# A change to a kernel

A Trainium2 kernel in Tile. Each change is traced through the code before it is run; then its result is given, and at the end why.

## The inputs

From the reference program:

~~~python
D_MODEL = 1024
BATCH = 1
SEQ = 256
DEPTH = 2
CONV_WIDTH = D_MODEL // 2
CONV_HEADS = 8
CONV_K = 3
POOL_WIDTH = D_MODEL // 2
POOL_WINDOWS = (2, 4, 8, 16)
POOL_GROUPS = len(POOL_WINDOWS)
POOL_GROUP_DIM = POOL_WIDTH // POOL_GROUPS
MIX_WIDTH = CONV_WIDTH + POOL_WIDTH
IN_COLS = 4 * CONV_WIDTH + 2 * POOL_WIDTH
NORM_EPS = 1e-6
N_MIXERS = 4
HEAD_DIM = 64
Q_BLOCK = 128
D_FF = 2816
EPS = 1e-6
NEG = -1e30
FORCE = 1e9
NSA_HQ = 16
NSA_HKV = 4
CMP_BLOCK = 32
CMP_STRIDE = 16
CMP_HIDDEN = 256
SEL_BLOCK = 64
SEL_TOPK = 16
NSA_WINDOW = 512
NSA_IN = NSA_HQ * HEAD_DIM + 6 * NSA_HKV * HEAD_DIM + 3 * NSA_HQ
DIFF_H = 8
DIFF_IN = 3 * DIFF_H * 2 * HEAD_DIM
GDN_H = 8
GDN_DK = 128
GDN_DV = 128
GDN_CONV = 4
GDN_CHUNK = 64
GDN_QKV = GDN_H * (2 * GDN_DK + GDN_DV)
GDN_IN = GDN_QKV + 2 * GDN_H + GDN_H * GDN_DV
SWA_HQ = 16
SWA_HKV = 4
SWA_WINDOW = 128
SWA_IN = (SWA_HQ + 2 * SWA_HKV) * HEAD_DIM
f32 = jnp.float32
_drawn_inputs = setup_inputs
def setup_inputs(seed=0):
    out = dict(first_inputs(seed))
    for name, value in second_inputs(seed + 1).items():
        if name != "x":
            out[name + "_2"] = value
    return out
def setup_inputs(seed=0):
    import zlib
    import numpy as np
    out = dict(_drawn_inputs(seed))
    spreads = {}
    factors = {'g_post': 2.785,
     'ffn1_norm_2': 5.364,
     'mix_norm_2': 3.338,
     'ffn2_norm_2': 6.351,
     'nsa_q_norm_2': 8.0,
     'nsa_k_norm_2': 8.0,
     'nsa_cmp_pos_2': 8.0,
     'diff_q_norm_2': 5.885,
     'diff_k_norm_2': 7.162,
     'diff_subln_2': 7.621}
    for name, (base, spread) in spreads.items():
        noise = np.random.default_rng([zlib.crc32(name.encode()), seed]).standard_normal(out[name].shape)
        drawn = base * np.exp(spread * noise) if base else spread * noise
        out[name] = __import__('jax').numpy.asarray(drawn.astype(out[name].dtype))
    for name, factor in factors.items():
        out[name] = (out[name] * factor).astype(out[name].dtype)
    return out
~~~

## The kernel

This version passes the check below. Parts that the changes do not touch are left out, as marked.

~~~python
import math
from contextlib import ExitStack
import numpy as np
import concourse.bass as bass
import concourse.tile as tile
from concourse import mybir
from concourse._compat import with_exitstack
F32 = mybir.dt.float32
F32R = mybir.dt.float32r
I32 = mybir.dt.int32
AF = mybir.ActivationFunctionType
ALU = mybir.AluOpType
AX = mybir.AxisListType
T = 256
# ... lines 15 to 17 left out
NFF = DFF // 128
EPS = 1e-6
NEG = -1e30
CLAMP = -1e29
WIN = (2, 4, 8, 16)
NCMP = 15
CB = 32
NSLOPE = [2.0 ** (-8.0 * i / 16) for i in range(1, 17)]
DSLOPE = [2.0 ** (-8.0 * i / 8) for i in range(1, 9)]
LAM_INIT = 0.8 - 0.6 * math.exp(-0.3)
RING_RAW, RING_HI, RING_LO = 4, 3, 3
# ... lines 29 to 34 stand in the diff
          ("win", 10): [(1, 0, 1)], ("wout", 0): [(1, 1, 0)], ("wout", 1): [(1, 2, 0)], ("wout", 2): [(1, 3, 0)],
          ("gap", 0): [(1, 4, 1), (1, 5, 1), (1, 6, 1), (1, 7, 1)]}
ADA_PE = [(l, j) for v in ADA_AT.values() for l, j, pe in v if pe]
URG = 300
RS_A, RS_B, RS_C = 0.3755206278511626, -3.334403276049452, 4.9973733441164345
class Layout:
    def __init__(self):
        self.cols = {}
        self.n = 0
    def add(self, name, n):
        self.cols[name] = (self.n, n)
        self.n += n
CL = Layout()
for _n, _w in (("ident", 128), ("ones", 128), ("nbias", 384),
               ("cbias", 30), ("valid", 2), ("invalid", 2), ("corr", 64), ("nsl", 32), ("nsl4", 32), ("invs", 16), ("invd", 32)):
    CL.add(_n, _w)
PL = Layout()
for _n, _w in (("g_pre", 16), ("b_ada", 48), ("g_post", 16), ("ccol", 8), ("w_conv", 24), ("pool_scale", 8),
               ("ffn1", 16), ("mix", 16), ("ffn2", 16), ("kn0", 1), ("kn12", 2), ("qn", 1), ("dqn", 1), ("dkn", 1), ("subln", 1), ("pos", 32),
# ... lines 54 to 56 left out
def weave(prep, post):
    hi, lo = prep
    n, m = len(lo), len(post)
    out = list(hi)
    i = j = 0
    while i < n or j < m:
        if j < m and (i >= n or j * n <= i * m):
            out.append(post[j])
            j += 1
        else:
            out.append(lo[i])
            i += 1
    return out
class Stream:
    def __init__(self, nc, pool):
        self.nc, self.pool = nc, pool
        self.src, self.raw, self.hl, self.done = [], [], [], []
# ... lines 74 to 76 left out
    def add(self, ap, cols, split=True):
        self.src.append((ap, cols, split))
        self.raw.append(None)
        self.hl.append(None)
        self.done.append(False)
        return len(self.src) - 1
    def pump(self):
        while self.nd < len(self.src) and (self.nd < RING_RAW or self.done[self.nd - RING_RAW]):
            i = self.nd
            ap, cols, _ = self.src[i]
            t = self.pool.tile([128, CW], F32, tag="raw", name=f"raw{i}", bufs=RING_RAW)
# ... lines 88 to 90 left out
            for dst, a in self.sides.get(i, ()):
# ... lines 92 to 95 left out
    def ahead(self, i, n):
        while n and i + 1 < len(self.src):
            i += 1
            n -= self.src[i][2]
        return i
    def prep(self, upto):
        nc = self.nc
        hi, lo = [], []
        while self.npd <= min(upto, len(self.src) - 1):
# ... lines 105 to 109 left out
            def alloc(i=i):
                h = self.pool.tile([128, CW], F32R, tag="hi", name=f"hi{i}", bufs=RING_HI)
                l = self.pool.tile([128, CW], F32R, tag="lo", name=f"lo{i}", bufs=RING_LO)
                self.hl[i] = (h, l)
            npiece = 2 if cols >= 512 else 1
            w = cols // npiece
            for p in range(npiece):
                def fh(i=i, p=p, w=w, alloc=alloc):
                    if p == 0:
                        alloc()
                    sl = slice(p * w, (p + 1) * w)
# ... lines 121 to 131 left out
def body(ctx: ExitStack, tc, d, out, stop=99):
    nc = tc.nc
    V, A, PE = nc.vector, nc.scalar, nc.tensor
    sb = ctx.enter_context(tc.tile_pool(name="sb", bufs=1))
    ps = ctx.enter_context(tc.tile_pool(name="ps", bufs=1, space=bass.MemoryType.PSUM))
    st = Stream(nc, sb)
    def mm(o, lhsT, rhs, start, stop):
        PE.matmul(o, lhsT, rhs, start=start, stop=stop, skip_group_check=True)
    def mm3(o, wh, wl, ah, al, start, stop):
        mm(o, wh, ah, start, False)
        mm(o, wh, al, False, False)
        mm(o, wl, ah, False, stop)
    def t512(name, dt=F32):
        return sb.tile([128, 512], dt, tag="t512", name=name, bufs=8)
    def t256(name):
        return sb.tile([128, 256], F32, tag="t256", name=name, bufs=4)
    def tiny(name, n):
        return sb.tile([128, 64], F32, tag="tiny", name=name, bufs=12)[:, :n]
    def pmm(name):
        return ps.tile([128, 512], F32, tag="mm", name=name, bufs=4)
    def p_s(name):
        return ps.tile([128, 512], F32, tag="s", name=name, bufs=2)
    def p_pt(name):
        return ps.tile([128, 512], F32, tag="pt", name=name, bufs=1)
    def p_o(name):
        return ps.tile([128, 512], F32, tag="o", name=name, bufs=1)
    cst = sb.tile([128, CL.n], F32, name="cst")
    par = sb.tile([128, PL.n], F32, name="par")
    x = sb.tile([128, KD, T], F32, name="x")
    xh = sb.tile([128, KD, T], F32R, name="xh")
    xl = sb.tile([128, KD, T], F32R, name="xl")
    S2 = sb.tile([128, 512], F32, name="S2")
    rB = sb.tile([128, T], F32, name="rB")
    def C(name):
        o, n = CL.cols[name]
        return cst[:, o:o + n]
    def P(name):
        o, n = PL.cols[name]
        return par[:, o:o + n]
    regA = sb.tile([128, NFF * T], F32, tag="regA", name="regA0")
# ... lines 172 to 175 left out
    regB = sb.tile([128, NFF * T], F32R, tag="regB", name="regB0")
    yh, yl = regB[:, 0:2048], regB[:, 2048:4096]
    crow = [t512("crow") for i in range(2)]
# ... lines 179 to 184 left out
    sid = {}
    def add(key, ap, cols, split=True):
        sid[key] = st.add(ap, cols, split)
# ... lines 188 to 190 left out
    for nm, lo, hi in (("win", NKM, 12), ("wout", 0, 4), ("gap", 0, 1)):
        for j in range(lo, hi):
            if nm != "gap":
                add((nm, 0, j), d[nm][0, j], 2048)
# ... lines 195 to 197 left out
            for l, i, pe in ADA_AT.get((nm, j), ()):
# ... lines 199 to 205 left out
    def add_ffn(n):
        for j in range(NFF):
            add(("fin", n, j), d["fin"][n, j], 2048)
        for j in range(4):
            for q, (k0, k1) in enumerate(FK):
# ... lines 211 to 213 left out
    for nm in ("kc", "vc"):
        add((nm,), d["n_" + nm], 2048)
    for nm in ("nk", "w1", "nq0", "w1b", "nv", "gt", "nq1"):
        if nm[:2] == "w1":
            o = 2 * (nm == "w1b")
            for i in range(o, o + 2):
                add(("w1", i), d["n_w1"][i], 2048, False)
        elif nm == "gt":
            add(("gt",), d["n_gt"], 8 * 128)
        else:
            for i in range(2):
                add((nm, i), d[nm][i], 2048)
    for i in range(4):
# ... lines 227 to 237 stand in the diff
    st.sides[sid["wk", 1]] = [(cst[:, NC0:], d["cst"][:, NC0:])]
    st.sides[sid["wk", 3]] = [(par[:, NP0:], d["par"][:, NP0:])]
    st.sides[sid["wk", 5]] = [(wpool, d["wpool"])]
    st.pump()
    state = {"pend": [], "done": False}
    LA = 2
    def run(quanta, pre=(), bg=()):
        for f in pre:
            f()
        n, m, e = len(quanta), len(bg), 0
        for i, q in enumerate(quanta):
# ... lines 249 to 260 left out
    def in_order(on):
        if on:
            state["man"] = tc.manual_schedule(engines=MAN)
            state["man"].__enter__()
        elif state.get("man"):
            state.pop("man").__exit__(None, None, None)
    def step(key, quanta, post, pre=(), extra_bg=(), keep=False):
        i = sid[key] if key is not None else None
        preps = st.prep(st.ahead(i, LA)) if i is not None else ([], [])
        pend = list(state["pend"])
        extra_bg = [urgent(f) for f in extra_bg]
        run(quanta, pre, weave(preps, pend + list(extra_bg)))
        state["pend"] = list(post)
    def pair_quanta(pt, key, ah, al, ks, koff=0, first=True, last=True, order="j", per=4):
        seq = []
        if order == "j":
            seq = [(j, k) for j in range(2) for k in ks]
        else:
            seq = [(j, k) for k in ks for j in range(2)]
        out = []
        for a in range(0, len(seq), per):
            def f(a=a):
                h, l = st.hl[sid[key]]
                for n in range(a, min(a + per, len(seq))):
                    j, k = seq[n]
                    w = slice(k * 256 + j * 128, k * 256 + (j + 1) * 128)
                    if order == "j":
                        s_ = first and k == ks[0]
                    else:
                        s_ = first and n == 0
                    mm3(pt[:, j * 256:(j + 1) * 256], h[:, w], l[:, w], ah(k + koff), al(k + koff),
                        s_, last and k == ks[-1])
            out.append(f)
# ... lines 294 to 296 left out
    def rsqrt(y, v, scratch):
        a, b = scratch
        V.tensor_scalar(y.bitcast(I32), v.bitcast(I32), -0.5, float(0x5F3759DF), op0=ALU.mult, op1=ALU.add)
        V.tensor_tensor(a, y, y, op=ALU.mult)
        V.tensor_tensor(b, a, v, op=ALU.mult)
        V.scalar_tensor_tensor(a, b, RS_B, b, op0=ALU.add, op1=ALU.mult)
        V.scalar_tensor_tensor(y, a, RS_C, y, op0=ALU.add, op1=ALU.mult)
        V.tensor_tensor(a, y, y, op=ALU.mult)
        V.scalar_tensor_tensor(b, a, -0.5 * RS_A ** 3, v, op0=ALU.mult, op1=ALU.mult)
        V.scalar_tensor_tensor(y, b, 1.5 * RS_A, y, op0=ALU.add, op1=ALU.mult)
    tok = {}
    def stats(halves, given=None):
        cell = {"p": given}
        def a():
            p = p_s("ssq")
            n = 0
            for t_ in range(2):
                for hf in range(halves):
                    mm(p[:, t_:t_ + 1], S2[:, hf * 256 + t_ * 128:hf * 256 + (t_ + 1) * 128], C("ones")[:, 0:1],
# ... lines 316 to 318 left out
        def b():
            v = tiny("vx", 2)
            V.tensor_scalar(v, cell["p"][:, 0:2], 1.0 / D, EPS, op0=ALU.mult, op1=ALU.add)
            y = tiny("rx", 2)
# ... lines 323 to 325 left out
                V.tensor_scalar(dg[:, t_ * 128:(t_ + 1) * 128], C("ident"), y[:, t_:t_ + 1], None, op0=ALU.mult)
# ... lines 327 to 342 left out
    def squares(j):
        def c():
# ... lines 345 to 347 left out
            else:
                sq = t512("sq")
# ... lines 350 to 357 left out
    G1 = sb.tile([128, 2, 8], F32, name="G1")
# ... lines 359 to 377 left out
        def f():
            r = st.raw[sid["ada", l, j]]
            for i in range(2):
                V.tensor_tensor_reduce(out=scr, in0=r[:, i * 1024:(i + 1) * 1024], in1=cact, scale=1.0, scalar=0.0,
                                       op0=ALU.mult, op1=ALU.add, accum_out=mod[:, l, 2 * j + i:2 * j + i + 1])
            st.finish(sid["ada", l, j])
            ada_fin(l, j, mod[:, l, 2 * j:2 * j + 2])
        return f
    def make_h(l, k):
        def f():
            t_ = t256("hx")
            V.scalar_tensor_tensor(t_, x[:, k, :], G1[:, l, k:k + 1], rB, op0=ALU.mult, op1=ALU.mult)
            A.activation(xh[:, k, :], t_, AF.Identity, bias=SH[:, l, k:k + 1])
            V.scalar_tensor_tensor(xl[:, k, :], t_, SH[:, l, k:k + 1], xh[:, k, :].bitcast(F32),
                                   op0=ALU.add, op1=ALU.subtract)
        return f
    pp = [sb.tile([128, 384], F32, name=f"pp{i}", tag="P", bufs=5)[:, 0:16 + T] for i in range(2)]
# ... lines 395 to 402 left out
    def post_pool(pt, l, g):
        cell = {}
        def a():
# ... lines 406 to 413 left out
            s_ = 1
# ... lines 415 to 436 left out
    def post_uc(pt, l, j):
# ... lines 438 to 441 left out
        def b():
            w = P("w_conv")[:, (l * 4 + j) * 3:(l * 4 + j) * 3 + 3]
            c1, c2, c3 = t256("c1"), t256("c2"), sb.tile([128, 384], F32, tag="PT", name="cv", bufs=3)[:, 0:256]
# ... lines 445 to 461 left out
    def post_y(pv, half):
        def a():
            if half == 0:
                ycell["ss"] = tiny("ssy", 4)
            for t_ in range(2):
                q = 2 * half + t_
                sq = t512("sq")
# ... lines 469 to 477 left out
    def norm_y():
        ss, v = ycell["ss"], ycell["v"]
# ... lines 480 to 483 left out
        for t_ in range(2):
            V.tensor_scalar(dg[:, t_ * 128:(t_ + 1) * 128], C("ident"), y[:, t_:t_ + 1], None, op0=ALU.mult)
# ... lines 486 to 498 left out
    def sq_pe(j):
        def a():
            sq = t512("sq")
# ... lines 502 to 509 left out
    def y_quanta(pv, l, m):
        half, part = m % 2, 1 - m // 2
        seq = [(t_, i) for t_ in range(2) for i in range(4)]
        if m < 3:
            seq = [(t_, i) for i in range(4) for t_ in range(2)]
        out_ = []
        for a0 in range(0, 8, 2):
            def f(a0=a0):
                h, lo = st.hl[sid["wout", l, m]]
                for t_, i in seq[a0:a0 + 2]:
                    k = part * 4 + i
                    tsl = slice(k * 256 + t_ * 128, k * 256 + (t_ + 1) * 128)
                    w = slice(i * 512, (i + 1) * 512)
                    mm(pv[t_], yh[:, tsl], h[:, w], k == 4, False)
                    mm(pv[t_], yl[:, tsl], h[:, w], False, False)
                    mm(pv[t_], yh[:, tsl], lo[:, w], False, k == 3)
# ... lines 526 to 529 left out
        def f():
            r = st.raw[sid["ada", l, j]]
            p = cell["p"] = bank("ad")
            for k in range(8):
                g = k % 3
                mm(p[g * 32:(g + 1) * 32, 0:256], cst_c[:, k, :], r[:, k * 256:(k + 1) * 256], k < 3, k > 4)
            t_ = cell["t"] = t256("adr")
            A.copy(t_[0:96], p[0:96, 0:256])
            st.finish(sid["ada", l, j])
# ... lines 539 to 562 left out
            def f(i=i):
                h, l = st.hl[sid["wk", k]]
                for j in range(2):
                    w = slice(i * 256 + j * 128, i * 256 + (j + 1) * 128)
                    mm3(kpt[i][:, j * 256:(j + 1) * 256], h[:, w], l[:, w], X_H(k), X_L(k), k == 0 and j == 0, k == 7)
# ... lines 568 to 573 left out
    for l in range(2):
# ... lines 575 to 590 left out
        for j in range(NKM if l == 0 else 0, 12):
            key = ("win", l, j)
# ... lines 593 to 631 left out
    def boundary():
        pend = state["pend"]
        cut = len(pend) - 3
        state["pend"] = []
        return pend[:cut], pend[cut:]
# ... lines 637 to 700 left out
        for t_ in range(2):
# ... lines 702 to 709 left out
    def tok_quanta(pv, key, half, ahead=False):
        seq = [(t_, i) for t_ in range(2) for i in range(4)]
# ... lines 712 to 715 left out
            def f(a0=a0):
                h, l = st.hl[sid[key]]
                for t_, i in seq[a0:a0 + 2]:
                    k = half * 4 + i
                    tsl = slice(t_ * 128, (t_ + 1) * 128)
                    w = slice(i * 512, (i + 1) * 512)
                    mm(pv[t_], xh[:, k, tsl], h[:, w], k == 0, False)
                    mm(pv[t_], xl[:, k, tsl], h[:, w], False, False)
                    mm(pv[t_], xh[:, k, tsl], l[:, w], False, k == 7)
# ... lines 725 to 746 left out
            def f():
                p = p_pt(nm + "T")
                for j in range(2):
                    for t_ in range(2):
                        PE.transpose(p[:, j * 256 + t_ * 128:j * 256 + (t_ + 1) * 128],
                                     cell["qn"][t_][:, (2 * n + j) * 128:(2 * n + j + 1) * 128], C("ident"))
                dst[n](p)
            return f
        return [a, b, c, e(0), e(1)]
    def tr_unit(u, eng=None):
        def f():
            p = p_pt("PT")
            for i in range(3):
                PE.transpose(p[:, i * 128:(i + 1) * 128], u["s"][:, i * 128:(i + 1) * 128], C("ident"))
            s_ = sb.tile([128, 384], F32, tag="PT", name="PTs", bufs=3)
            A.copy(s_, p[:, 0:384])
            u["pt"] = s_
        return f
    def pipeline(units, lag_x=1, lag_t=2, lag_v=3):
        n = len(units)
        slots = []
        for s_ in range(n + lag_v):
# ... lines 769 to 779 left out
    def post_res(pt, j, gnext):
        def a():
            xx = x[:, 2 * j:2 * j + 2, :].rearrange("p k t -> p (k t)")
            V.tensor_tensor(xx, pt, xx, op=ALU.add)
        return [a] + post_x(j, gnext)
    def out_proj(key, oh, ol, gnext, plan, rest):
        O_H = lambda k: oh[:, k * 256:(k + 1) * 256]
        O_L = lambda k: ol[:, k * 256:(k + 1) * 256]
        pts = [pmm(f"op{i}") for i in range(3)]
        pq = lambda i, ks, first, last, per=4: pair_quanta(pts[i], (key, i), O_H, O_L, ks, first=first, last=last,
                                                           order="k", per=per)
        pend = list(state["pend"])
        state["pend"] = []
        for n, (ks, bg) in enumerate(plan):
            qs = [q for i in range(3) for q in pq(i, ks, n == 0, False, 2)]
# ... lines 795 to 802 left out
        pt = pmm("op3")
        step((key, 3), pair_quanta(pt, (key, 3), O_H, O_L, range(8), order="j"), post_res(pt, 3, gnext))
        state["pend"] = state["pend"] + stats(2)
    def nsa():
        ra = sb.tile([128, NFF * T], F32, tag="regA", name="nsaA")
        rb = sb.tile([128, NFF * T], F32R, tag="regB", name="nsaB")
        oh, ol = rb[:, 0:2048], rb[:, 2048:4096]
# ... lines 810 to 812 left out
        vv = ra[:, 4104:5128]
# ... lines 814 to 822 left out
        def init():
# ... lines 824 to 830 left out
        def post_c(pt, pi):
            def a():
                rv = rB[:, None, :]
                lo = c2[pi][0:64].rearrange("p (a b) t -> p a b t", b=2)
                hi = c2[pi][64:128].rearrange("p (a b) t -> p a b t", b=2)
# ... lines 836 to 888 left out
        def ktilde_a():
# ... lines 890 to 892 left out
            kk = sb.tile([128, 128], F32, tag="ge", name="kk", bufs=3)
            V.tensor_copy(kk[:, 0:60], p[:, 0:60])
            sq = sb.tile([128, 128], F32, tag="ge", name="ksq", bufs=3)
# ... lines 896 to 903 left out
        def ktilde_b():
# ... lines 905 to 909 left out
            for n_ in range(2):
                pa = slice(n_ * 64, n_ * 64 + 64)
                hd = lambda t_: t_[pa].rearrange("p (i n c) -> p n i c", i=2, n=2)[:, n_]
                V.scalar_tensor_tensor(ksel[pa, :, 0:15], hd(cell["kk"]), gk0[pa], hd(y), op0=ALU.mult, op1=ALU.mult)
        pre, late = boundary()
        pt = pmm("kc")
        step(("kc",), pair_quanta(pt, ("kc",), X_H, X_L, range(8), order="k"), late + [init] + post_c(pt, 0), pre=pre)
        pt = pmm("vc")
        step(("vc",), pair_quanta(pt, ("vc",), X_H, X_L, range(8)), post_c(pt, 1) + [fill_kcp(0), fill_kcp(1)])
        def k_dst(b):
            def f(p):
                o = ksel[:, :, 16:272] if b == 0 else kwin
                A.activation(o, two(p), AF.Copy, scale=gq[:, b:b + 1])
# ... lines 923 to 925 left out
        def group(key, post, ahead=False, bg0=(), bg1=()):
            pv = [pmm(key + "0"), pmm(key + "1")]
            step((key, 0), tok_quanta(pv, (key, 0), 0, ahead), [], extra_bg=bg0)
            step((key, 1), tok_quanta(pv, (key, 1), 1), post(pv), extra_bg=bg1)
        def post_v(pv):
            def f():
                for t_ in range(2):
                    A.activation(vv[:, t_ * 512:(t_ + 1) * 512], pv[t_], AF.Copy, scale=tok["r"][:, t_:t_ + 1])
            return [f]
# ... lines 935 to 958 left out
        obank = {}
        def gate_view(g, b):
            return gts.rearrange("p (t kv g b) -> p t kv g b", t=2, kv=4, g=4)[:, :, :, g, b]
        def cmp_units(g):
            u = {}
            def b(us):
                s_ = sb.tile([128, 128], F32, tag="ge", name="sc", bufs=3)[:, 0:120].rearrange(
# ... lines 966 to 969 left out
            def b1():
                s8 = u["s8"]
                mx = tiny("cmx", 8)
# ... lines 973 to 978 left out
            def b2():
# ... lines 980 to 984 left out
                rc = tiny("crc", 8)
# ... lines 986 to 991 left out
            def c():
# ... lines 993 to 995 left out
                s_ = sb.tile([128, 384], F32, tag="PT", name="PCs", bufs=3)
# ... lines 997 to 1002 left out
        def pair_unit(g, i, b, cmp_b):
            us = [{}, {}]
            slopes = [NSLOPE[(2 * i + n) * 4 + g] for n in range(2)]
            W = (slice(0, 128), slice(128, 384))
            c0 = 16 if b == 0 else 0
            WS = ((0, 128 + c0), (128 + c0, 384 + 2 * c0))
            kk = ksel if b == 0 else kwin
            qo = i * 256
            def S():
                for u in us:
                    u["p"] = p_s("S")
                for t_, (s0, s1) in enumerate(WS):
                    for n, u in enumerate(us):
                        pa = slice(n * 64, n * 64 + 64)
                        mm(u["p"][:, s0:s1], qhat[g][pa, qo + t_ * 128:qo + (t_ + 1) * 128],
                           kk[pa, i, 0:s1 - s0], True, True)
            def M():
                mx = tiny("mx", 4)
                nb = C("nbias")
# ... lines 1022 to 1028 left out
                for n, u in enumerate(us):
                    u["s"] = sb.tile([128, 384], F32, tag="P", name="P", bufs=5)
                    for t_, w in enumerate(W):
                        ws = slice(WS[t_][0] + c0, WS[t_][1])
                        V.tensor_tensor_reduce(out=u["s"][:, w], in0=u["p"][:, ws], in1=nb[:, w], scale=1.0,
                                               scalar=-3e38, op0=ALU.add, op1=ALU.max,
                                               accum_out=mx[:, 2 * n + t_:2 * n + t_ + 1])
                nm_ = tiny("nm", 4)
# ... lines 1037 to 1039 left out
            def X():
                l = tiny("l", 4)
                for n, u in enumerate(us):
                    for t_, w in enumerate(W):
                        q = 2 * n + t_
                        A.activation(u["s"][:, w], u["s"][:, w], AF.Exp, bias=us[0]["nm"][:, q:q + 1],
                                     scale=slopes[n], accum_out=l[:, q:q + 1])
                us[0]["l"] = l
            def G():
                rc = tiny("rc", 4)
                V.reciprocal(rc, us[0]["l"])
                rv = rc.rearrange("p (n t) -> p n t", n=2)
                gv = gts.rearrange("p (t kv g b) -> p kv t g b", t=2, kv=4, g=4)[:, 2 * i:2 * i + 2, :, g, 1 + b]
                V.tensor_tensor(rv, rv, gv, op=ALU.mult)
                for n, u in enumerate(us):
                    for t_, w in enumerate(W):
                        V.tensor_scalar(u["s"][:, w], u["s"][:, w], rc[:, 2 * n + t_:2 * n + t_ + 1], None, op0=ALU.mult)
            def Tr():
                for u in us:
                    tr_unit(u)()
            def Av():
                if i == 0 and b == 0:
                    obank[g] = p_o("O")
                o = obank[g]
                vo = b * 256 + i * 128
                for kb in range(2):
                    for n, u in enumerate(us):
                        mm(o[n * 64:(n + 1) * 64, i * 256 + kb * 128:(i + 1) * 256],
                           vv[:, kb * 512 + vo + n * 64:kb * 512 + vo + (n + 1) * 64],
                           u["pt"][:, 0:256] if kb == 0 else u["pt"][:, 256:384],
                           i == 0 and b == 0 and kb == 0, kb == 1)
            return {"S": S, "M": M, "X": X, "G": G, "T": Tr, "V": Av}
        def evac(g):
            def f():
                w = slice(g * 512, (g + 1) * 512)
                A.copy(oh[:, w], obank[g])
                V.tensor_tensor(ol[:, w], obank[g], oh[:, w].bitcast(F32), op=ALU.subtract)
# ... lines 1077 to 1079 left out
        slots = pipeline(units, 1, 1, 2)
        seq = {g: [] for g in range(4)}
        mark = {}
        for s_, sl in enumerate(slots):
            g, r = s_ // 4, s_ % 4
            lst = seq[min(g, 3)]
            lst += sl
            if g < 4 and r == 1:
                lst.append(cmps[g][1])
            elif g < 4 and r == 2:
                lst += [cmps[g][2], cmps[g][3]]
            if r == 1 and g >= 1:
                lst += [cmps[g - 1][4], evac(g - 1)]
                mark.setdefault(g, len(lst))
        group("nq1", lambda pv: norm_tok(pv, C("invs")[:, 8:16], [q_dst(2), q_dst(3)], "nq1"),
              bg0=seq[0][:len(seq[0]) // 2], bg1=seq[0][len(seq[0]) // 2:])
        pend_, state["pend"] = state["pend"], []
        run([], (), weave(([], pend_), seq[1]))
        cut = mark[3]
        out_proj("no", oh, ol, P("ffn2")[:, 0:8],
                 [([0, 1], seq[2]), ([2, 3], seq[3][:cut]), ([4, 5], seq[3][cut:])], [6, 7])
# ... lines 1101 to 1103 left out
    ffn(1, P("ffn1")[:, 8:16])
    if stop == 4:
        return dump()
    ffn(2, P("mix")[:, 8:16])
    if stop == 5:
        return dump()
    def diff():
        ra = sb.tile([128, NFF * T], F32, tag="regA", name="difA")
        rb = sb.tile([128, NFF * T], F32R, tag="regB", name="difB")
        oh, ol = rb[:, 0:2048], rb[:, 2048:4096]
        vv = ra[:, 0:2048]
        hat = [ra[:, 2048 + (g % 3) * 1024:2048 + (g % 3 + 1) * 1024] for g in range(4)]
        gk = sb.tile([128, 1], F32, name="gk")
        nlam = sb.tile([128, 1], F32, name="nlam")
        gsub = sb.tile([128, 1], F32, name="gsub")
        def init():
            V.tensor_scalar(gk, P("dkn"), P("dqn"), 0.125, op0=ALU.mult, op1=ALU.mult)
            lm = P("lam").rearrange("p (a b c) -> p a b c", a=2, b=2)
            pr = t256("lamp")[:, 0:128].rearrange("p (a c) -> p a c", a=2)
            V.tensor_tensor(pr, lm[:, :, 0], lm[:, :, 1], op=ALU.mult)
            ls = tiny("ls", 2)
            V.tensor_reduce(ls, pr, axis=AX.X, op=ALU.add)
            A.activation(ls, ls, AF.Exp)
# ... lines 1127 to 1251 stand in the diff
    return np.asarray(v, np.float32).reshape(-1, 128).T
def _pack(w, cols):
    k = w.shape[0] // 128
    w = w[:, np.asarray(cols).reshape(-1)].reshape(k, 128, -1, 256)
    return np.ascontiguousarray(w.transpose(2, 1, 0, 3)).reshape(-1, 128, k * 256)
def _pack_rows(w, width):
    k = w.shape[0] // 128
    per = 2048 // width
    w = w.reshape(k // per, per, 128, width).transpose(0, 2, 1, 3)
    return np.ascontiguousarray(w).reshape(k // per, 128, per * width)
def _consts():
    c = {}
    c["ident"] = np.eye(128)
# ... lines 1265 to 1271 left out
    iv[:, 0:4] = np.repeat(1.0 / np.array(DSLOPE), 2).reshape(4, 4)
    c["invd"] = np.tile(iv.reshape(-1), (128, 1))
    nb = np.zeros((128, 384))
    for t0, c0, n in ((0, 0, 128), (128, 128, 256)):
        dist = (p[:, None] + t0) - np.arange(n)[None, :]
        nb[:, c0:c0 + n] = np.where(dist >= 0, -dist, NEG)
    c["nbias"] = nb
# ... lines 1279 to 1286 left out
def _layout(inp):
    f = lambda n: np.asarray(inp[n], np.float32)
    r = {}
    r["x"] = np.ascontiguousarray(f("x")[0].T.reshape(8, 128, T).transpose(1, 0, 2))
# ... lines 1291 to 1293 left out
    p["ccol"] = f("c").reshape(8, 128).T
# ... lines 1295 to 1297 left out
    p["w_conv"] = np.concatenate([w.T.reshape(4, 128, 3).transpose(1, 0, 2).reshape(128, 12) for w in f("w_conv")], 1)
    p["pool_scale"] = np.concatenate([_tiles(v) for v in f("pool_scale")], 1)
    for k, n in (("ffn1", "ffn1_norm_2"), ("mix", "mix_norm_2"), ("ffn2", "ffn2_norm_2")):
# ... lines 1301 to 1322 left out
    for j in range(4):
        cols.append(np.concatenate([blk(j * 128), blk(1024 + j * 128)]))
        cols.append(np.concatenate([blk(512 + j * 128), blk(1536 + j * 128)]))
    r["win"] = np.stack([_pack(w, cols) for w in f("w_in")])
    seq4 = [np.arange(j * 256, (j + 1) * 256) for j in range(4)]
    wk = f("w_in")[0][:, np.concatenate(cols[:NKM])]
    r["wk"] = np.ascontiguousarray(wk.reshape(8, 128, NKM * 256).transpose(1, 0, 2))
    r["wout"] = np.stack([np.stack([_pack_rows(w[r0:r0 + 512, h0:h0 + 512], 512)[0] for r0 in (512, 0) for h0 in (0, 512)])
# ... lines 1331 to 1334 left out
    r["fin"] = np.stack([_pack(fi[n % 2][n // 2], fcols) for n in range(4)])
    r["fout"] = np.stack([_pack(fo[n % 2][n // 2], seq4) for n in range(4)])
    w = f("nsa_w_in_2")[0]
    for nm, o in (("kc", 1024), ("vc", 1280)):
        r["n_" + nm] = _pack(w, [np.arange(o, o + 256)])[0]
    r["nv"] = _pack_rows(np.concatenate([w[:, 1792:2048], w[:, 2304:2560]], 1), 512)
    r["nk"] = _pack_rows(np.concatenate([w[:, 1536:1792], w[:, 2048:2304]], 1), 512)
    gt = np.zeros((8, 128, 128), np.float32)
    gt[:, :, 0:48] = w[:, 2560:2608].reshape(8, 128, 48)
    r["n_gt"] = np.ascontiguousarray(gt.transpose(1, 0, 2)).reshape(128, 1024)
    hcols = [np.concatenate([np.arange((kv * 4 + g) * 64, (kv * 4 + g + 1) * 64) for kv in range(4)]) for g in range(4)]
    for i in range(2):
        r[f"nq{i}"] = _pack_rows(w[:, np.concatenate(hcols[2 * i:2 * i + 2])], 512)
    w1 = f("nsa_cmp_w1_2")[0]
    w1 = [_pack_rows(w1[i], 256) for i in range(2)]
    r["n_w1"] = np.stack([w1[i % 2][i // 2] for i in range(4)])
    r["n_out"] = _pack(f("nsa_w_out_2")[0][np.concatenate(hcols)], seq4)
    w = f("diff_w_in_2")[0]
    r["d_v"] = np.concatenate([_pack_rows(w[:, 2048 + i * 512:2048 + (i + 1) * 512], 512) for i in range(2)])
# ... lines 1354 to 1360 stand in the diff
    import concourse.tile as _tile
    from concourse.bass_utils import run_bass_kernel_spmd as _run
    nc = _bacc.Bacc("TRN2", target_bir_lowering=False, num_devices=1)
    arrays, d = {}, {}
    for name, a in _layout(inputs).items():
        key = f"in_{name}_dram"
        arrays[key] = a
        d[name] = nc.dram_tensor(key, a.shape, mybir.dt.from_np(a.dtype), kind="ExternalInput").ap()
    out = nc.dram_tensor("out_0_dram", (128, KD, T), F32, kind="ExternalOutput").ap()
    with _tile.TileContext(nc) as tc:
        body(tc, d, out)
    r = _run(nc, [arrays], core_ids=[0])
    o = r.results[0]["out_0_dram"]
    return np.ascontiguousarray(o.transpose(1, 0, 2).reshape(D, T).T)[None]
~~~

## The check

Each version is built for the chip and then run in the instruction-level simulator with its race detector on. The run must end, and the outputs must be finite and agree with the reference within bounds. A version can fail by a data race, a semaphore race, a deadlock, NaN or inf, wrong values, a read of memory that it has not written, or a refusal by the build. The simulator fills memory that was never written with NaN and refuses most reads of bytes that still belong to an earlier tile. Tile gives a tile its slot at its first write; tiles of one tag take their slots in the order in which the code first writes them, while other ready work may be reordered; a deadlock over slots is found when the kernel is built.

## Change 1, to the kernel above

~~~diff
--- before.py
+++ after.py
@@ -29,6 +29,11 @@
 CW = 2048
 NKM = 6
 GAP_WIN = 2
+DORD = (("dqk", 0), ("dv", 0), ("dqk", 1), ("dqk", 2), ("dqk", 3), ("dv", 1))
+DSEQ = ("S0", "M0", "S1", "X0", "M1", "G0", "X1", "T0", "V0", "G1", "T1", "V1", "N1", "N2", "N3", "O")
+DOFF = {"norm": (0, 1, 2, 4, 5), "S0": 6, "M0": 6, "S1": 7, "X0": 7, "M1": 7, "G0": 8, "X1": 8, "T0": 9, "G1": 9, "V0": 10,
+        "T1": 10, "V1": 11, "N1": 11, "N2": 12, "N3": 12, "O": 14}
+DSHIFT = (0, 0, 6, 3)
 ET = mybir.EngineType
 MAN = {ET.PE, ET.DVE, ET.Activation}
 ADA_AT = {("win", 6): [(0, 8, 1)], ("win", 7): [(0, 9, 1)], ("win", 8): [(0, 10, 1)], ("win", 9): [(0, 11, 1)],
@@ -227,11 +232,12 @@
         add(("no", i), d["n_out"][i], 2048)
     add_ffn(1)
     add_ffn(2)
-    for i in range(4):
-        add(("dv", i), d["d_v"][i], 2048)
-    for g in range(4):
+    for nm, g in DORD:
         for i in range(2):
-            add(("dqk", g, i), d["d_qk"][g, i], 2048)
+            if nm == "dv":
+                add(("dv", 2 * g + i), d["d_v"][2 * g + i], 2048)
+            else:
+                add(("dqk", g, i), d["d_qk"][g, i], 2048)
     for i in range(4):
         add(("do", i), d["d_out"][i], 2048)
     add_ffn(3)
@@ -1127,125 +1133,194 @@
             V.tensor_tensor(nlam, ls[:, 1:2], ls[:, 0:1], op=ALU.subtract)
             V.tensor_scalar(nlam, nlam, -LAM_INIT, None, op0=ALU.add)
             V.tensor_scalar(gsub, P("subln"), 1.0 - LAM_INIT, None, op0=ALU.mult)
-        pre, late = boundary()
+        W = (slice(0, 128), slice(128, 384))
         def post_v(pv, vh):
             def f():
                 for t_ in range(2):
                     A.activation(vv[:, t_ * 1024 + vh * 512:t_ * 1024 + (vh + 1) * 512], pv[t_], AF.Copy,
                                  scale=tok["r"][:, t_:t_ + 1])
             return f
-        for vh in range(2):
-            pv = [pmm("dv0"), pmm("dv1")]
-            step(("dv", 2 * vh), tok_quanta(pv, ("dv", 2 * vh), 0, vh == 0), late if vh == 0 else [],
-                 pre=pre if vh == 0 else ())
-            step(("dv", 2 * vh + 1), tok_quanta(pv, ("dv", 2 * vh + 1), 1),
-                 ([init] if vh == 0 else []) + [post_v(pv, vh)])
-        obank = {}
         def qk_dst(g):
             return [lambda p: A.copy(hat[g][:, 0:512], p),
                     lambda p: A.activation(hat[g][:, 512:1024], p, AF.Copy, scale=gk)]
-        W = (slice(0, 128), slice(128, 384))
-        def head(h):
-            us = [{}, {}]
-            slope = DSLOPE[h]
-            c3 = {}
-            def S():
-                ht, o = hat[h // 2], (h % 2) * 256
-                for u in us:
-                    u["p"] = p_s("S")
-                for t_, w in enumerate(W):
-                    for n, u in enumerate(us):
-                        pa = slice(n * 64, n * 64 + 64)
-                        mm(u["p"][:, w], ht[pa, o + t_ * 128:o + (t_ + 1) * 128],
-                           ht[pa, 512 + o:512 + o + (t_ + 1) * 128], True, True)
-            def M():
-                mx = tiny("mx", 4)
-                nb = C("nbias")
-                for n, u in enumerate(us):
-                    u["s"] = sb.tile([128, 384], F32, tag="P", name="P", bufs=5)
+        def heads(i):
+            c = {"s": [None, None]}
+            def S(n):
+                def f():
+                    ps_ = [p_s("S"), p_s("S")]
                     for t_, w in enumerate(W):
-                        V.tensor_tensor_reduce(out=u["s"][:, w], in0=u["p"][:, w], in1=nb[:, w], scale=1.0,
-                                               scalar=-3e38, op0=ALU.add, op1=ALU.max,
-                                               accum_out=mx[:, 2 * n + t_:2 * n + t_ + 1])
-                nm_ = tiny("nm", 4)
-                V.tensor_scalar(nm_, mx, -slope, None, op0=ALU.mult)
-                c3["nm"] = nm_
-            def X():
-                l = tiny("l", 4)
-                for n, u in enumerate(us):
+                        for u in range(2):
+                            pa = slice(u * 64, u * 64 + 64)
+                            mm(ps_[u][:, w], hat[i][pa, n * 256 + t_ * 128:n * 256 + (t_ + 1) * 128],
+                               hat[i][pa, 512 + n * 256:512 + n * 256 + (t_ + 1) * 128], True, True)
+                    c["p", n] = ps_
+                return f
+            def M(n):
+                def f():
+                    if n == 0:
+                        c["mx"], c["nm"], c["l"] = tiny("mx", 8), tiny("nm", 8), tiny("l", 8)
+                    c["s"][n] = []
+                    for u in range(2):
+                        t = sb.tile([128, 384], F32, tag="P", name="P", bufs=5)
+                        c["s"][n].append(t)
+                        for t_, w in enumerate(W):
+                            q = n * 4 + u * 2 + t_
+                            V.tensor_tensor_reduce(out=t[:, w], in0=c["p", n][u][:, w], in1=C("nbias")[:, w], scale=1.0,
+                                                   scalar=-3e38, op0=ALU.add, op1=ALU.max, accum_out=c["mx"][:, q:q + 1])
+                    w = slice(n * 4, n * 4 + 4)
+                    V.tensor_scalar(c["nm"][:, w], c["mx"][:, w], -DSLOPE[2 * i + n], None, op0=ALU.mult)
+                return f
+            def X(n):
+                def f():
+                    for u in range(2):
+                        for t_, w in enumerate(W):
+                            q = n * 4 + u * 2 + t_
+                            A.activation(c["s"][n][u][:, w], c["s"][n][u][:, w], AF.Exp, bias=c["nm"][:, q:q + 1],
+                                         scale=DSLOPE[2 * i + n], accum_out=c["l"][:, q:q + 1])
+                return f
+            def G(n):
+                def f():
+                    if n == 0:
+                        c["rc"], c["ra"] = tiny("rc", 8), tiny("rat", 4)
+                    w = slice(n * 4, n * 4 + 4)
+                    V.reciprocal(c["rc"][:, w], c["l"][:, w])
+                    ra = c["ra"][:, n * 2:n * 2 + 2]
+                    V.scalar_tensor_tensor(ra, c["l"][:, n * 4:n * 4 + 2], nlam, c["rc"][:, n * 4 + 2:n * 4 + 4],
+                                           op0=ALU.mult, op1=ALU.mult)
+                    s0, s1 = c["s"][n]
                     for t_, w in enumerate(W):
-                        q = 2 * n + t_
-                        A.activation(u["s"][:, w], u["s"][:, w], AF.Exp, bias=c3["nm"][:, q:q + 1], scale=slope,
-                                     accum_out=l[:, q:q + 1])
-                c3["l"] = l
-            def G():
-                rc = tiny("rc", 4)
-                V.reciprocal(rc, c3["l"])
-                V.tensor_scalar(rc[:, 2:4], rc[:, 2:4], nlam, None, op0=ALU.mult)
-                s0, s1 = us[0]["s"], us[1]["s"]
-                for t_, w in enumerate(W):
-                    V.tensor_scalar(s0[:, w], s0[:, w], rc[:, t_:t_ + 1], None, op0=ALU.mult)
-                    V.scalar_tensor_tensor(s0[:, w], s1[:, w], rc[:, 2 + t_:3 + t_], s0[:, w],
-                                           op0=ALU.mult, op1=ALU.add)
-            def Av():
-                p = p_o("dO")
-                v = lambda kb: vv[:, kb * 1024 + h * 128:kb * 1024 + (h + 1) * 128]
-                pt_ = us[0]["pt"]
-                mm(p[:, 0:128], pt_[:, 0:128], v(0), True, True)
-                mm(p[:, 128:256], pt_[:, 128:256], v(0), False, False)
-                mm(p[:, 128:256], pt_[:, 256:384], v(1), False, True)
-                o = t256("dOs")
-                A.copy(o, p[:, 0:256])
-                c3["o"] = o
-            def N():
-                o = c3["o"]
-                v, y = tiny("sv", 2), tiny("sy", 2)
-                sq = t256("dsq")
-                for t_ in range(2):
-                    w = slice(t_ * 128, (t_ + 1) * 128)
-                    V.tensor_tensor_reduce(out=sq[:, w], in0=o[:, w], in1=o[:, w], scale=1.0, scalar=0.0,
-                                           op0=ALU.mult, op1=ALU.add, accum_out=v[:, t_:t_ + 1])
+                        V.scalar_tensor_tensor(s0[:, w], s1[:, w], ra[:, t_:t_ + 1], s0[:, w], op0=ALU.mult, op1=ALU.add)
+                return f
+            def Tr(n):
+                def f():
+                    p = p_pt("PT")
+                    for j in range(3):
+                        PE.transpose(p[:, j * 128:(j + 1) * 128], c["s"][n][0][:, j * 128:(j + 1) * 128], C("ident"))
+                    c["pt", n] = sb.tile([128, 384], F32, tag="PT", name="PTs", bufs=3)
+                    A.copy(c["pt", n], p[:, 0:384])
+                return f
+            def Av(n):
+                def f():
+                    if n == 0:
+                        c["o"] = p_o("dO")
+                    p, o, pt_ = c["o"], n * 256, c["pt", n]
+                    v = lambda kb: vv[:, kb * 1024 + (2 * i + n) * 128:kb * 1024 + (2 * i + n + 1) * 128]
+                    mm(p[:, o:o + 128], pt_[:, 0:128], v(0), n == 0, True)
+                    mm(p[:, o + 128:o + 256], pt_[:, 128:256], v(0), False, False)
+                    mm(p[:, o + 128:o + 256], pt_[:, 256:384], v(1), False, True)
+                return f
+            def N1():
+                c["ss"] = tiny("sv", 4)
+                sq = t512("dsq")
+                for q in range(4):
+                    w = slice(q * 128, (q + 1) * 128)
+                    A.activation(sq[:, w], c["o"][:, w], AF.Square, accum_out=c["ss"][:, q:q + 1])
+            def N2():
+                r0 = c["rc"].rearrange("p (n u t) -> p n u t", n=2, u=2)[:, :, 0]
+                v, y = tiny("sw", 4), tiny("sy", 4)
+                c["f"] = y
+                v2, y2 = (t.rearrange("p (n t) -> p n t", n=2) for t in (v, y))
+                V.tensor_tensor(v2, c["ss"].rearrange("p (n t) -> p n t", n=2), r0, op=ALU.mult)
+                V.tensor_tensor(v2, v2, r0, op=ALU.mult)
                 V.tensor_scalar(v, v, 1.0 / 128, EPS, op0=ALU.mult, op1=ALU.add)
-                rsqrt(y, v, (tiny("sa", 2), tiny("sb", 2)))
-                for t_ in range(2):
-                    w = slice(t_ * 128, (t_ + 1) * 128)
-                    V.tensor_scalar(o[:, w], o[:, w], y[:, t_:t_ + 1], None, op0=ALU.mult)
+                rsqrt(y, v, (tiny("sa", 4), tiny("sb", 4)))
+                V.tensor_tensor(y2, y2, r0, op=ALU.mult)
+            def N3():
+                o = c["os"] = t512("dOs")
+                for q in range(4):
+                    w = slice(q * 128, (q + 1) * 128)
+                    A.activation(o[:, w], c["o"][:, w], AF.Copy, scale=c["f"][:, q:q + 1])
             def O():
                 p = p_pt("OT")
-                for t_ in range(2):
-                    PE.transpose(p[:, t_ * 128:(t_ + 1) * 128], c3["o"][:, t_ * 128:(t_ + 1) * 128], C("ident"))
-                w = slice(h * 256, (h + 1) * 256)
-                A.activation(oh[:, w], p[:, 0:256], AF.Copy, scale=gsub)
-                V.scalar_tensor_tensor(ol[:, w], p[:, 0:256], gsub, oh[:, w].bitcast(F32),
-                                       op0=ALU.mult, op1=ALU.subtract)
-            return {"S": S, "M": M, "X": X, "G": G, "T": tr_unit(us[0]), "V": Av, "N": N, "O": O}
-        hs = [head(h) for h in range(8)]
-        seq = {}
-        for h in range(10):
-            lst = seq[h] = []
-            if h < 8:
-                lst += [hs[h]["S"]]
-            if 1 <= h < 9:
-                lst += [hs[h - 1]["G"]]
-            if h < 8:
-                lst += [hs[h]["M"]]
-            if 1 <= h < 9:
-                lst += [hs[h - 1]["T"]]
-            if h < 8:
-                lst += [hs[h]["X"]]
-            if 1 <= h < 9:
-                lst += [hs[h - 1]["V"], hs[h - 1]["N"]]
-            if h >= 2:
-                lst += [hs[h - 2]["O"]]
-        for g in range(4):
-            pv = [pmm("dqk0"), pmm("dqk1")]
-            step(("dqk", g, 0), tok_quanta(pv, ("dqk", g, 0), 0), [], extra_bg=seq[2 * g - 2] if g >= 1 else ())
-            step(("dqk", g, 1), tok_quanta(pv, ("dqk", g, 1), 1),
-                 norm_tok(pv, C("invd")[:, g * 8:(g + 1) * 8], qk_dst(g), f"d{g}"),
-                 extra_bg=seq[2 * g - 1] if g >= 1 else ())
-        out_proj("do", oh, ol, P("ffn2")[:, 8:16], [([0, 1, 2, 3], seq[6]), ([4], seq[7]), ([5], seq[8]), ([6], seq[9])], [7])
+                for q in range(4):
+                    w = slice(q * 128, (q + 1) * 128)
+                    PE.transpose(p[:, w], c["os"][:, w], C("ident"))
+                w = slice(i * 512, (i + 1) * 512)
+                A.activation(oh[:, w], p, AF.Copy, scale=gsub)
+                V.scalar_tensor_tensor(ol[:, w], p, gsub, oh[:, w].bitcast(F32), op0=ALU.mult, op1=ALU.subtract)
+            return {"S0": S(0), "S1": S(1), "M0": M(0), "M1": M(1), "X0": X(0), "X1": X(1), "G0": G(0), "G1": G(1),
+                    "T0": Tr(0), "T1": Tr(1), "V0": Av(0), "V1": Av(1), "N1": N1, "N2": N2, "N3": N3, "O": O}
+        slots = {}
+        def at(s_, f):
+            slots.setdefault(s_, []).append(f)
+        pre, late = boundary()
+        hd = [heads(i) for i in range(4)]
+        late = late + [init]
+        for n, f in enumerate(late):
+            at(n // 2, f)
+        n = 0
+        for f in pre:
+            f()
+        for nm, g in DORD:
+            pv = [pmm(nm + "0"), pmm(nm + "1")]
+            for half in range(2):
+                key = (nm, g, half) if nm == "dqk" else (nm, 2 * g + half)
+                hi, lo = st.prep(st.ahead(sid[key], LA))
+                qs = tok_quanta(pv, key, half, nm == "dqk" and g == 0 and half == 0)
+                for j, q in enumerate(qs):
+                    q()
+                    for f in hi[j::4]:
+                        f()
+                    for f in slots.get(n, ()):
+                        f()
+                    for f in (lo[j // 2:j // 2 + 1] if j % 2 else ()):
+                        f()
+                    n += 1
+            if nm == "dv":
+                slots.setdefault(n, []).insert(0, post_v(pv, g))
+            else:
+                norm = norm_tok(pv, C("invd")[:, g * 8:(g + 1) * 8], qk_dst(g), f"d{g}")
+                for f, o in zip(norm, DOFF["norm"]):
+                    at(n + o, f)
+                for k in DSEQ:
+                    at(n + DOFF[k] + DSHIFT[g], hd[g][k])
+        O_H = lambda k: oh[:, k * 256:(k + 1) * 256]
+        O_L = lambda k: ol[:, k * 256:(k + 1) * 256]
+        pts = [None] * 4
+        def oq(j, ch):
+            def f():
+                if pts[j] is None:
+                    pts[j] = pmm(f"op{j}")
+                h, l = st.hl[sid["do", ch]]
+                for k in range(2):
+                    for m in range(2):
+                        w = slice(k * 1024 + (2 * j + m) * 128, k * 1024 + (2 * j + m + 1) * 128)
+                        kk = 2 * ch + k
+                        mm3(pts[j][:, m * 256:(m + 1) * 256], h[:, w], l[:, w], O_H(kk), O_L(kk),
+                            kk == 0 and m == 0, kk == 7)
+            return f
+        plan = [(j, ch) for jj in (0, 2) for ch in (0, 1) for j in (jj, jj + 1)]
+        plan += [(j, 2) for j in range(4)] + [(j, 3) for j in range(4)]
+        hi, lo = st.prep(sid["do", 2])
+        for m, (j, ch) in enumerate(plan):
+            oq(j, ch)()
+            if m == 7:
+                h_, l_ = st.prep(sid["do", 3])
+                hi, lo = hi + h_, lo + l_
+            if m == 11:
+                hi, lo = st.prep(sid["fin", 3, 0])
+            if m == 13:
+                h_, l_ = st.prep(sid["fin", 3, 1])
+                hi, lo = hi + h_, lo + l_
+            if hi:
+                hi.pop(0)()
+            for f in slots.get(n, ()):
+                f()
+            if lo:
+                lo.pop(0)()
+            n += 1
+            if ch == 3:
+                ps_ = post_res(pts[j], j, P("ffn2")[:, 8:16])
+                if j < 3:
+                    slots.setdefault(n, []).extend(ps_)
+                else:
+                    state["pend"] = ps_ + stats(2)
+        left = [k for k in slots if k >= n and slots[k]]
+        assert not left, left
+    in_order(True)
     diff()
     if stop == 6:
+        in_order(False)
         return dump()
     ffn(3, None, final=True)
 def _tiles(v):
@@ -1354,7 +1429,7 @@
     dq = [np.concatenate([blk(2 * g * 128), blk((2 * g + 1) * 128), blk(1024 + 2 * g * 128), blk(1024 + (2 * g + 1) * 128)])
           for g in range(4)]
     r["d_qk"] = np.stack([_pack_rows(w[:, c_], 512) for c_ in dq])
-    r["d_out"] = _pack(f("diff_w_out_2")[0], seq4)
+    r["d_out"] = _pack_rows(f("diff_w_out_2")[0], 1024)
     return r
 def kernel(**inputs):
     import concourse.bacc as _bacc
~~~

### Trace

1. Hunks in order.
   - Constants: `DORD`, `DSEQ`, `DOFF` and `DSHIFT` are added; no memory is touched.
   - Stream order: `dqk`/`dv` weight tiles are added in `DORD` order (rings raw 4, hi 3, lo 3).
   - `diff()`: per-head closures become `heads(i)` over two heads. Tags touched include `s`, `pt`, `o`, `mm`, `P`, `PT`, `tiny` and `t512`. A slot table replaces `step`, and the output projection becomes `oq`.
   - Call site: `in_order(True)` comes before `diff()`.
   - Host: `d_out` is packed with `_pack_rows(..., 1024)`.

2. Slot numbers. `tok_quanta` yields 4 quanta per half, so each `DORD` item takes 8 slots. Ends are dqk0 8, dv0 16, dqk1 24, dqk2 32, dqk3 40, dv1 48.
   - Pair 0: S0/M0 14, S1/X0/M1 15, G0/X1 16, T0/G1 17, V0/T1 18, V1/N1 19, N2/N3 20, O 22.
   - Pair 1: the same plus 16, so S0 30, V0 34, O 38.
   - Pair 2 (base 32, shift 6): S0 44, V0 48, N3 50, O 52.
   - Pair 3 (base 40, shift 3): S0 49, G0 51, V0 53, N3 55, O 57.

3. Are `hat` and `vv` written before they are read? The norm of g ends at base+4 and base+5: 12/13 for pair 0 (S0 14), 28/29 for pair 1 (30), 36/37 for pair 2 (44), 44/45 for pair 3 (49). `hat[3]` shares `hat[0]`'s bytes, whose last read is in slot 15. Pairs 0 and 1 need heads 0 to 3 of `vv`, written in slot 16. Pair 2 needs the other half in slot 48, where V0 is already queued; `slots.setdefault(n, []).insert(0, post_v(pv, g))` puts the write first.

4. Scalars: `late` plus `init` occupy slots 0 and 1. `gk` is first used in slot 13, `nlam` in 16, `gsub` in 22. All have been written by then.

5. PSUM `s`, 2 buffers: can S1 deadlock behind S0 on an in-order PE? S1 needs banks that M0 reads, and M0 is in slot 14 while S1 is in slot 15. M0 needs only S0. Pair 3's S0 (49) follows pair 2's M1 (45).

6. PSUM `o`, 1 buffer, is now held from V0 to N3: 18–20, 34–36, 48–50, 53–55. These never overlap. PSUM `pt`, 1 buffer: every user writes and evacuates within one function, so no holder spans another allocation.

7. `mm`, 4 buffers: each item takes two, and its pair is reused 16 slots later. dqk0's norm ends in slot 13 and the banks return at 16; dv0 is evacuated in 16 and its banks return at 24. `pts[0]` and `pts[1]` (slots 48, 49) can use dqk3's banks, whose norm ended by 45. `pts[2]` and `pts[3]` (52, 53) use dv1's, evacuated in slot 48.

8. Accumulation flags in `Av`: V0's first matmul starts, clearing the bank's bits. Columns 128–255 are then written without start: overwrite, then add. For n=1, columns 256–383 with `n == 0` false find clear bits and overwrite. That is the Trainium skill's PSUM idiom of `first_mm` only on the first matmul in the bank, with disjoint columns. In `oq`, `kk == 0 and m == 0` is the first matmul of each bank, and m=1 overwrites on clear bits. Channels come in order 0, 1, 2, 3 for every j.

9. SBUF tags. `P` (5): pair 2 holds 4 tiles, last read in slots 46 to 48; pair 3 starts in 49. `PT` (3): two per pair, each consumed by V one slot later. `t512`: `dsq` is short, and `dOs` spans two slots. `tiny` (12): a pair makes 10 (mx, nm, l, rc, rat, sv, sw, sy, sa, sb). Pair 1 overlaps dqk2's norm in slots 32–36, whose tinies are partly left out. At slot 34, pair 1 keeps only `rc` needed later (to N2), with mx, nm, l and rat finished by slot 33. At slot 50, pair 2's rc, sv, sw, sy, sa, sb stand beside pair 3's mx, nm and, after N3, l: 9. No excess is visible.

10. Weight ring: the loop emits `hi[j::4]` and only `lo[0]`, `lo[1]`. Would a longer `lo` be dropped? `st.ahead(sid[key], LA)` advances one tile per half, since all tiles here are split, and `npiece = 2` for 2048 columns. That is two pieces if each list gets one per piece; the appends are left out. At entry the preceding `step` had prepared dqk(0,0) and dqk(0,1), leaving exactly dv0.

11. Ring in the projection. After dv3, do0 and do1 are prepared. `prep(do,2)` pops at m=0,1 into dv3's slot, already read. do3 pops at m=7,8 into do0's slot, last read at m=5. fin0 pops at m=11,12 into do1's, last read at m=7. fin1 pops at m=13,14 into do2's, last read at m=11. The resets of `hi, lo` at m=11 find empty lists. do2 is ready for m=8, and do3 (m=7,8) for m=12.

12. Does `oh` precede its reader? Channel 2 runs at n=56 with O at 52. Channel 3 runs at n=60 with O at 57. Channels 0 and 1 have O at 22 and 38, before 48. `post_res` for j=0..2 goes to slots 61 to 63, and the loop ends after slot 63, so the assertion holds. j=3 goes to `pend` with `stats(2)`, as `out_proj` left it.

13. Arithmetic. Unnormalised output is s0 + s1·(l0·nlam/l1), i.e. l0 times the old result. N2 forms ss·r0²/128+EPS, then y·r0. `rc` view `(n u t)` at u=0 gives (n,t), matching q=2n+t for `ss` and `f`. O writes 512 columns at i·512, so head 2i+n lies at (2i+n)·256. l0 is at least 1 from the row maximum, hence finite.

14. Host packing: `_pack_rows(w, 1024)` gives (4,128,2048) with column k·1024+output, and `oq` reads k·1024+(2j+m)·128. This matches `x[:, 2j:2j+2]`. The shape equals the old one, so `do` tiles keep 2048 columns.

15. Operand rules: `tensor_tensor_reduce` reads one PSUM and one SBUF tensor. ScalarE Square and scaled Copy read PSUM and write SBUF. O's vector op takes one PSUM input. No engine touches PSUM illegally. N1 and N3 on ScalarE and O's two readers are joined by data dependencies, `oh` in O's case.

16. `in_order(True)`: `manual_schedule` is entered, and the printed exit is only under `stop == 6`. Whether `ffn(3, ..., final=True)` exits or enters again is in left-out lines. This remains a risk, not a finding. Within `diff()` every producer is emitted before its consumer on the three ordered engines, so fixed order adds no visible cycle.

17. Weighing: no certain fault appears. The riskiest new access is pair 2's V0 reading the second half of `vv` in slot 48, closed by `insert(0, post_v(pv, g))`. The remaining risks are unseen `tiny` counts and the manual-schedule exit. The forecast is a pass.

Verdict before the run: it passes the check (chance of passing: 77 in 100).

### Result

The version passed the check.

## Why change 1 passed

A near version read memory that it had not written, or went out of bounds:

~~~text
RuntimeError: Attempt to read data for sbuf tensor difA_10709 (id: 1129) accessed memory that's potentially conflicting with
  - gh2_8593 (line 643, id: 951)
~~~

From that version to this one:

~~~diff
--- before.py
+++ after.py
@@ -34,4 +34,5 @@
 DOFF = {"norm": (0, 1, 2, 4, 5), "S0": 6, "M0": 6, "S1": 7, "X0": 7, "M1": 7, "G0": 8, "X1": 8, "T0": 9, "G1": 9, "V0": 10,
         "T1": 10, "V1": 11, "N1": 11, "N2": 12, "N3": 12, "O": 14}
+DSHIFT = (0, 0, 6, 3)
 ET = mybir.EngineType
 MAN = {ET.PE, ET.DVE, ET.Activation}
@@ -1273,5 +1274,5 @@
                     at(n + o, f)
                 for k in DSEQ:
-                    at(n + DOFF[k], hd[g][k])
+                    at(n + DOFF[k] + DSHIFT[g], hd[g][k])
         O_H = lambda k: oh[:, k * 256:(k + 1) * 256]
         O_L = lambda k: ol[:, k * 256:(k + 1) * 256]
~~~

The riskiest spot is pair 2's read of the second half of `vv`. `DORD` puts `("dv", 1)` last, so `post_v(pv, 1)` runs in slot 48. `Av` of `heads(2)` reads heads 4 and 5, which are columns 512–767 of each 1024-column block, all in that half.

`DSHIFT[2] = 6` puts V0 in slot 32+10+6 = 48 and V1 in 49. `slots.setdefault(n, []).insert(0, post_v(pv, g))` puts the write ahead of the V0 already queued in slot 48.

The near version used `at(n + DOFF[k], hd[g][k])`, so V0 and V1 fell in slots 42 and 43, before the write. Those columns of `ra` had not been written as `difA`. The message reports a read for `difA_10709` that conflicts with `gh2_8593`, evidently an earlier tile on the same bytes. It does not name the reading instruction; the matmul in pair 2's V0 is the likely one.

The deciding rule comes from the code and the message: a tile's bytes must be written under its own name, in emitted order, before a matmul reads them. Pair 3's shift of 3 is not needed for `vv`: unshifted, its V0 falls in slot 50. It keeps pair 3's M0 at 49 instead of 46, where pair 2 still holds `P` tiles; what happens without it is not run.

On a chip. No chip run of this version is shown, and a pass in the simulator leaves that open.

The trace in hindsight. Step 3 decided it, and step 17 named the same access as the riskiest. Recounting slots 44, 48, 49 and 53, the `o` spans, the weight-ring reuse in step 11 and the slots of step 12 gives the trace's figures. Step 9 (the `norm_tok` tinies), step 10 (the `prep` appends) and step 16 (the exit from `manual_schedule`) rested on left-out lines. The pass settles these for the build and the simulator: no slot deadlock, no dropped piece and no unclosed schedule stopped the run.

To carry over. When a change reorders projections and spreads their consumers over numbered slots, compute for each read of a shared tile the slot in which the columns it reads are written and the slot of the read. Where the two are equal, check the order within the slot.
